# A change to a kernel

A Trainium2 kernel in raw Bass. Each change is traced through the code before it is run; then its result is given, and at the end why.

## The inputs

From the reference program:

~~~python
D_MODEL = 1024
BATCH = 1
SEQ = 512
DEPTH = 2
DEC_BATCH = 8
DEC_SEQ = 4
PAST_LEN = 4096
PAGE_SIZE = 128
N_EVEN = (DEPTH + 1) // 2
N_ODD = DEPTH // 2
N_VMIX = max(N_ODD - 1, 0)
MIX_A = D_MODEL // 2
H_A = 4
DV_A = MIX_A // H_A
DK_A = DV_A // 2
KA_DIM = H_A * DK_A
GK_RANK = 16
GK_NORM = 16.0
MIX_B = D_MODEL - MIX_A
H_B = 4
DV_B = MIX_B // H_B
N_B = 128
KB_DIM = H_B * N_B
SPLIT_SIZES = (KA_DIM, KA_DIM, MIX_A, MIX_A, GK_RANK, KB_DIM, KB_DIM, MIX_B, MIX_B)
IN_EVEN = sum(SPLIT_SIZES)
CHUNK = 64
LB_FLOOR = 1e-20
N_C = 64
H_C = D_MODEL // N_C
D_DECAY_LORA = 64
D_AAA_LORA = 64
D_MV_LORA = 32
D_GATE_LORA = 128
FFN_DIM = -(-8 * D_MODEL // (3 * 256)) * 256
PLE_DIM = 256
RMS_EPS = 1e-6
GN_EPS = 64e-5
kernel_name = 'gla_hgrn2_rwkv7_hybrid_step'
~~~

The reference program's inputs, by name, type and shape:

~~~text
x_prompt: float32 [1, 512, 1024]
x_sample: float32 [8, 4, 1024]
p_prompt: float32 [2, 1, 512, 256]
p_sample: float32 [2, 8, 4, 256]
state_gla: float32 [1, 8, 4, 64, 128]
state_hgrn: float32 [1, 8, 4, 128, 128]
state_rwkv: float32 [1, 8, 16, 64, 64]
state_shift: float32 [1, 8, 1024]
norm_mix: float32 [2, 1024]
norm_ffn: float32 [2, 1024]
norm_ple: float32 [2, 1024]
norm_final: float32 [1024]
w_in_even: float32 [1, 1024, 3600]
w_gk2: float32 [1, 16, 256]
b_gk: float32 [1, 256]
gla_norm: float32 [1, 128]
hgrn_gamma: float32 [1, 512]
hgrn_norm: float32 [1, 128]
w_out_even: float32 [1, 1024, 1024]
rw_mu: float32 [1, 6, 1024]
rw_wr: float32 [1, 1024, 1024]
rw_wk: float32 [1, 1024, 1024]
rw_wv: float32 [1, 1024, 1024]
rw_wo: float32 [1, 1024, 1024]
rw_w0: float32 [1, 1024]
rw_w1: float32 [1, 1024, 64]
rw_w2: float32 [1, 64, 1024]
rw_a0: float32 [1, 1024]
rw_a1: float32 [1, 1024, 64]
rw_a2: float32 [1, 64, 1024]
rw_v0: float32 [0, 1024]
rw_v1: float32 [0, 1024, 32]
rw_v2: float32 [0, 32, 1024]
rw_g1: float32 [1, 1024, 128]
rw_g2: float32 [1, 128, 1024]
rw_kk: float32 [1, 1024]
rw_ka: float32 [1, 1024]
rw_rk: float32 [1, 16, 64]
rw_lnw: float32 [1, 1024]
rw_lnb: float32 [1, 1024]
w_ffn_gate: float32 [2, 1024, 2816]
w_ffn_up: float32 [2, 1024, 2816]
w_ffn_down: float32 [2, 2816, 1024]
w_ple: float32 [2, 256, 1024]
w_ple_gate: float32 [2, 1024, 1024]
~~~

## The kernel

This version passes the check below. Parts that the changes do not touch are left out, as marked.

~~~python
from contextlib import ExitStack
import numpy as np
import concourse.bass as bass
from concourse import mybir
F32 = mybir.dt.float32
F32R = mybir.dt.float32r
ACT = mybir.ActivationFunctionType
ALU = mybir.AluOpType
ds = bass.ds
P = 128
D = 1024
KT = D // P
# ... lines 13 to 44 left out
    def at(self, step):
        if self.known is not None:
            return self.sem, self.known[self.name, step]
        return self.sem, 1
# ... lines 49 to 51 left out
VCOL = {}
# ... lines 53 to 64 left out
    return np.concatenate(masks + [scan_resets(CE), p // ST == np.arange(NB)[None, :]], 1).astype(np.float32)
def scan_resets(chunk):
    t = np.arange(T)
    keep = np.where(t < TP, t % chunk != 0, t % ST != 0)
    return np.broadcast_to(keep, (P, T))
def odd_tables():
    p, t = np.arange(P)[:, None], np.arange(CO)[None, :]
    s = p % CO
    same_head = p // NC == np.arange(P)[None, :] // NC
    halves = []
    for level in range(1, 6):
        m = 1 << (level - 1)
        halves.append((s // (2 * m) == t // (2 * m)) & (s % (2 * m) < m) & (t % (2 * m) >= m))
    prompt = [s < t, s <= t]
    sample = [(s < t) & (s // ST == t // ST), (s <= t) & (s // ST == t // ST)]
    head = [(2 * k + p // NC) == np.arange(HC)[None, :] for k in range(KT)]
    batch = [s // ST == np.arange(NB)[None, :]]
    return np.concatenate([scan_resets(CO), same_head] + halves + prompt + sample + head + batch, 1).astype(np.float32)
def head_spread():
    return (np.arange(HC)[:, None] == np.arange(D)[None, :] // NC).astype(np.float32)
TABC = 1104
def trunk(nc, a, o, known, seen, stop=99):
    ctx = ExitStack()
    with ctx:
        def sb(name, shape, dt=F32):
            return ctx.enter_context(nc.sbuf_tensor(name, shape, dt))
        def sem(name):
            return ctx.enter_context(nc.semaphore(name))
        class Section:
            def __init__(self, name):
                def signal(by):
                    return Signal(sem(f"{name}_{by}"), f"{name}_{by}", seen, known)
                self.pe, self.act, self.dve = signal("pe"), signal("act"), signal("dve")
                self.pool, self.dma = signal("pool"), signal("dma")
        hT = sb("hT", [P, KT, T])
        xs_byte = (nc.sbuf_base + 31) // 32 * 32
        xs = sb("x_split", [P, 2 * KT * T], F32R)
        xh = xs[:, 0:KT * T].rearrange("p (k t) -> p k t", k=KT)
        xl = xs[:, KT * T:2 * KT * T].rearrange("p (k t) -> p k t", k=KT)
        raw = sb("w_raw", [P, 2, FT * P])
        wh = sb("w_head", [P, 2, FT * P], F32R)
        wl = sb("w_rest", [P, 2, FT * P], F32R)
        ident = sb("ident", [P, P])
        ones = sb("ones", [P, P])
        vec = sb("vectors", [P, 2, P])
        eps = sb("epsilons", [P, 3])
        eps_rms, eps_gn, bias17 = eps[:, 0:1], eps[:, 1:2], eps[:, 2:3]
        tab = sb("tables", [P, TABC])
        MIXC = 30016
        mix_byte = (nc.sbuf_base + 31) // 32 * 32
        mix = sb("mix", [P, MIXC])
        ps = ctx.enter_context(nc.psum_tensor("ps", [P, 8, 512], F32))
        def col(name, i=0):
            half, at, _ = VCOL[name]
            return vec[:, half, at + i:at + i + 1]
        raw_in = [sem("slabA_loaded"), sem("slabB_loaded")]
        head_ok = [sem("slabA_head"), sem("slabB_head")]
        rest_ok = [sem("slabA_rest"), sem("slabB_rest")]
        mm_ok = [sem("productA"), sem("productB")]
        bank_free = [sem("banksA_read"), sem("banksB_read")]
        x_free = sem("input_tile_read")
        def W(name, layer):
            return a[name][layer]
        w_in = W("w_in_even", 0)
        stages = {}
        order = []
        def stage(name, n, units):
            stages[name] = (n, units)
            order.append(name)
        X = (xh, xl)
        stage("v_a", 2, [(w_in, EVEN_IN["v_a"], 256, 0, KT, X), (w_in, EVEN_IN["v_a"] + 128, 256, 0, KT, X)])
        stage("i_b", 2, [(w_in, EVEN_IN["i_b"], 256, 0, KT, X), (w_in, EVEN_IN["i_b"] + 128, 256, 0, KT, X)])
        stage("gk", 1, [(w_in, EVEN_IN["gk"], 0, 0, KT, X)])
        for name, n in (("f_b", 2), ("k_a", 1), ("q_a", 1), ("q_b", 2), ("g_a", 2), ("g_b", 2)):
            stage(name, n, [(w_in, EVEN_IN[name], 256, 0, KT, X), (w_in, EVEN_IN[name] + 128, 256, 0, KT, X)])
        stage("w_out", 4, [(W("w_out_even", 0), 0, 256, 0, KT, X), (W("w_out_even", 0), 128, 256, 0, KT, X)])
        base = mix_byte
        hid = nc.alloc_sbuf_tensor_at("hidden_split", [P, 2, FT, T], F32R, offset=base)
        ple = nc.alloc_sbuf_tensor_at("ple_split", [P, 2, PLE // P, T], F32R, offset=base + 4 * 2 * FT * T)
        MIXF = 2 * FT * T + 2 * (PLE // P) * T
        PLEW = 17600
        plew = nc.alloc_sbuf_tensor_at("ple_weight_split", [P, 2, PLE // P, D], F32R, offset=base + 4 * PLEW)
        plew_raw = nc.alloc_sbuf_tensor_at("ple_weight_raw", [P, PLE // P, D], F32, offset=base + 4 * 24000)
        def tail_stages(i):
            for half in range(2):
                c = half * FT * P
                stage(f"up{i}{half}", FT, [(W("w_ffn_gate", i), c, 128, 0, KT, X), (W("w_ffn_up", i), c, 128, 0, KT, X)])
                stage(f"down{i}{half}", 4, [(W("w_ffn_down", i), 0, 256, c, FT, (hid[:, 0], hid[:, 1])),
                                            (W("w_ffn_down", i), 128, 256, c, FT, (hid[:, 0], hid[:, 1]))])
# ... lines 154 to 161 left out
        stage("rw_o", 4, [(W("rw_wo", 0), 0, 256, 0, KT, X), (W("rw_wo", 0), 128, 256, 0, KT, X)])
        tail_stages(1)
        used = {}
# ... lines 165 to 179 left out
        def sp_stage(sp, name):
            n, units = stages[name]
            def load(i):
                for s, (w, c, step, row, kt, _) in enumerate(units):
# ... lines 184 to 190 left out
                with sp.Fori(0, n) as i:
                    load(i)
            else:
                for i in range(n):
                    load(i)
        def act_head(act, name, s, i):
            use, kt = used[name][s] + i, stages[name][1][s][4]
            act.wait_ge(raw_in[s], 16 * use + 16)
            act.wait_ge(mm_ok[s], use)
            act.activation(wh[:, s, 0:kt * P], raw[:, s, 0:kt * P], ACT.Copy).then_inc(head_ok[s], 1)
        def dve_rest(dve, name, s, i):
            use, kt = used[name][s] + i, stages[name][1][s][4]
            dve.wait_ge(head_ok[s], use + 1)
            dve.tensor_tensor(wl[:, s, 0:kt * P], raw[:, s, 0:kt * P], wh[:, s, 0:kt * P].bitcast(F32),
                              ALU.subtract).then_inc(rest_ok[s], 1)
        def ahead(split, eng, name, s, i, last):
            if not last:
                split(eng, name, s, i + 1)
                return
            at = order.index(name) + 1
            while at < len(order) and len(stages[order[at]][1]) <= s:
                at += 1
            if at < len(order):
                split(eng, order[at], s, 0)
        def unit_products(pe, name, i, s, ready=None, freed=False):
            _, _, _, _, kt, (uh, ul) = stages[name][1][s]
            use = used[name][s] + i
            pe.wait_ge(head_ok[s], use + 1)
            pe.wait_ge(rest_ok[s], use + 1)
            pe.wait_ge(bank_free[s], use)
            for k in range(kt):
                if ready is not None:
                    ready(pe, k)
                for w, x, first in ((wh, uh, True), (wh, ul, False), (wl, uh, False)):
                    for h in range(2):
                        mm = pe.matmul(ps[:, 2 * s + h, 0:TH], w[:, s, k * P:(k + 1) * P],
                                       x[:, k, h * TH:(h + 1) * TH], start=first and k == 0,
                                       stop=k == kt - 1 and w is wl)
# ... lines 229 to 234 stand in the diff
                for s in range(len(units)):
                    unit_products(pe, name, i, s, freed=freed and last and s == len(units) - 1)
            first = 0
            if ready is not None:
                for s in range(len(units)):
                    unit_products(pe, name, 0, s, ready if s == 0 else None, freed and n == 1)
                first = 1
            each(pe, n, name, products, first)
        def out2(s):
            return ps[:, 2 * s:2 * s + 2, 0:TH]
        def two(ap):
            return ap.rearrange("p (h t) -> p h t", h=2)
        def cols(at, *shape):
            n = int(np.prod(shape))
            ap = mix[:, at:at + n]
            if len(shape) == 2:
                return ap.rearrange("p (a b) -> p a b", a=shape[0])
            if len(shape) == 3:
                return ap.rearrange("p (a b c) -> p a b c", a=shape[0], b=shape[1])
            return ap
        xtok = cols(0, 5, D)
        vrow = cols(5 * D, 2, P)
        vT = cols(0, KT, T)
        gate = cols(8 * T, KT, T)
        qq = cols(16 * T, KTILES, T)
        kk = cols(22 * T, KTILES, T)
        lg = cols(28 * T, KTILES, T)
        vtok = cols(34 * T, 5, D)
        ktok = cols(34 * T + 5 * D, 5, KTILES * P)
        soft = cols(34 * T + 5 * D, KTILES, T)
        pT = cols(34 * T + 5 * D + 5 * KTILES * P, 8, 5, CE)
        qk = cols(0, LEVELS, T)
        ee = cols(LEVELS * T, 2, T)
        oT = cols(22 * T, KT, T)
        sq = cols(34 * T, 2, T)
        rstd = cols(36 * T, 2, T)
        nrm = cols(38 * T, 2, T)
        lrT = cols(34 * T + 5 * D, T)
        wgk2 = cols(34 * T + 5 * D + 3300, HA * DKA)
        lbs = cols(34 * T + 5 * D + 5 * KTILES * P + 2500, 40)
        alias = nc.alloc_sbuf_tensor_at("even_scratch", [P, 8704], F32, offset=xs_byte)
# ... lines 276 to 434 left out
        E3 = Section("even_scores")
# ... lines 436 to 598 left out
        def pool_scores(pool):
            pool.wait_ge(*E2.dve.at(f"b{KTILES - 1}"))
            for n, (kt, level) in enumerate(steps):
# ... lines 602 to 604 left out
                if n >= 2:
                    pool.wait_ge(*E3.dve.at(f"qk{n - 2}"))
                pool.tensor_tensor(e[:, :, 0, :], mid, b[:, :, 0, :], ALU.subtract)
                pool.tensor_tensor(e[:, :, 1, :], b[:, :, 1, :], mid, ALU.subtract).then_inc(*E3.pool.done(f"e{n}"))
            for kt in range(KTILES):
                b, e = lg[:, kt, :], ee[:, kt % 2, :]
                if kt >= 2:
                    pool.wait_ge(*E3.dve.at(f"kh{kt - 2}"))
                else:
                    pool.wait_ge(*E3.dve.at(f"qk{len(steps) - 2 + kt}"))
# ... lines 615 to 618 left out
                ins.then_inc(*E3.pool.done(f"eh{kt}"))
        def dve_scores(dve):
            dve.wait_ge(mm_ok[0], used["w_out"][0])
            dve.wait_ge(mm_ok[1], used["w_out"][1])
            dve.wait_ge(*E2.dve.at(f"b{KTILES - 1}"))
            def factors(n):
                kt, level = steps[n]
                e, z = halves_of(ee[:, n % 2, :], level), halves_of(qk[:, level - 1, :], level)
                dve.wait_ge(*E3.act.at(f"e{n}"))
                if kt > 0:
                    dve.wait_ge(*E3.pe.at(f"g{heads_of[kt - 1][-1]}"))
                dve.tensor_tensor(z[:, :, 0, :], e[:, :, 0, :], halves_of(kk[:, kt, :], level)[:, :, 0, :], ALU.mult)
                dve.tensor_tensor(z[:, :, 1, :], e[:, :, 1, :], halves_of(qq[:, kt, :], level)[:, :, 1, :],
                                  ALU.mult).then_inc(*E3.dve.done(f"qk{n}"))
            def masked(j):
                h = jobs[j][1]
                b0 = 4 * (j % 2)
                dve.wait_ge(*E3.pe.at(f"g{h}"))
                if j > 0:
                    dve.wait_ge(*E3.dve.at(f"ps{jobs[j - 1][1]}"))
                for q in range(4):
# ... lines 640 to 643 left out
                    if q == 3:
                        dve.wait_ge(*E3.dve.at(f"a{h}_1"))
                    dve.tensor_tensor(out.rearrange("p (l c t) -> p l c t", l=nl, c=4),
                                      ps[:, b0 + q, 0:nl * 256].rearrange("p (l c t) -> p l c t", l=nl, c=4), m,
                                      ALU.mult).then_inc(*E3.dve.done(f"m{h}_{q}"))
                    if q > 0:
                        dve.wait_ge(*E3.dve.at(f"m{h}_{q}"))
                        if q > 1:
                            dve.wait_ge(*E3.dve.at(f"a{h}_{q - 1}"))
                        dve.tensor_tensor(mt[:, 0, 0:nl * 256], mt[:, 0, 0:nl * 256], out, ALU.add).then_inc(
                            *E3.dve.done(f"a{h}_{q}"))
                dve.wait_ge(*E3.dve.at(f"a{h}_3"))
                dve.tensor_tensor(pT[:, h, 0:4, :], mt[:, 0, 0:256].rearrange("p (c t) -> p c t", c=4),
                                  mt[:, 0, 256:512].rearrange("p (c t) -> p c t", c=4), ALU.add).then_inc(
                    *E3.dve.done(f"p{h}"))
                dve.tensor_tensor(mt[0:TS, 1, 0:96].rearrange("p (l t) -> p l t", l=3),
                                  ps[0:TS, b0 + 3, 256:352].rearrange("p (l t) -> p l t", l=3),
                                  lvmask[0:TS, 0:3, 0:TS], ALU.mult).then_inc(*E3.dve.done(f"s{h}"))
                dve.wait_ge(*E3.dve.at(f"s{h}"))
                dve.tensor_tensor(mt[0:TS, 1, 0:32], mt[0:TS, 1, 0:32], mt[0:TS, 1, 32:64], ALU.add).then_inc(
                    *E3.dve.done(f"s2{h}"))
                dve.wait_ge(*E3.dve.at(f"s2{h}"))
                dve.tensor_tensor(pT[0:TS, h, 4, 0:TS], mt[0:TS, 1, 0:32], mt[0:TS, 1, 64:96], ALU.add).then_inc(
                    *E3.dve.done(f"ps{h}"))
# ... lines 668 to 680 left out
            for kt in range(KTILES):
                b, e = lg[:, kt, :], ee[:, kt % 2, :]
                dve.wait_ge(*E3.act.at(f"eq{kt}"))
                dve.tensor_tensor(kk[:, kt, :], kk[:, kt, :], e, ALU.mult).then_inc(*E3.dve.done(f"kh{kt}"))
                dve.tensor_tensor(qq[:, kt, :], qq[:, kt, :], b, ALU.mult)
                dve.tensor_copy(ebl[:, kt, 0:NCE], b[:, 0:TP].rearrange("p (n c) -> p n c", c=CE)[:, :, CE - 1])
                dve.tensor_copy(ebl[:, kt, NCE:NCE + NB], b[:, TP:T].rearrange("p (n c) -> p n c", c=ST)[:, :, ST - 1]
                                ).then_inc(*E3.dve.done(f"qh{kt}"))
        def act_scores(act):
            for n in range(len(steps)):
                act.wait_ge(*E3.pool.at(f"e{n}"))
                w = span(steps[n][1])
                act.activation(ee[:, n % 2, 0:w], ee[:, n % 2, 0:w], ACT.Exp).then_inc(*E3.act.done(f"e{n}"))
            for kt in range(KTILES):
                act.wait_ge(*E3.pool.at(f"eh{kt}"))
                act.activation(ee[:, kt % 2, :], ee[:, kt % 2, :], ACT.Exp)
                act.activation(lg[:, kt, :], lg[:, kt, :], ACT.Exp).then_inc(*E3.act.done(f"eq{kt}"))
        def pe_scores(pe):
            for s in range(2):
                pe.wait_ge(bank_free[s], used["w_out"][s])
            pe.wait_ge(*E2.dve.at("qb"))
            pe.wait_ge(*E2.dve.at("kb3"))
            for j, (kt, h) in enumerate(jobs):
                _, r0, dk = rows(h)
                b0 = 4 * (j % 2)
                if j >= 2:
                    pe.wait_ge(*E3.dve.at(f"ps{jobs[j - 2][1]}"))
                for level in range(LEVELS + 1):
                    left = kk[r0:r0 + dk, kt, :] if level == 0 else qk[r0:r0 + dk, level - 1, :]
                    right = qq[r0:r0 + dk, kt, :] if level == 0 else left
                    if level:
                        pe.wait_ge(*E3.dve.at(f"qk{steps.index((kt, level))}"))
                    for c in range(NCE):
                        at = (level % 2) * 256 + (c // 2) * CE
                        mm = pe.matmul(ps[64 * (c % 2):64 * (c % 2) + CE, b0 + level // 2, at:at + CE],
                                       left[:, c * CE:(c + 1) * CE], right[:, c * CE:(c + 1) * CE],
                                       start=True, stop=True)
                    if level <= 2:
                        at = 256 + 32 * level
                        pe.matmul(ps[0:TS, b0 + 3, at:at + TS], left[:, TP:T], right[:, TP:T], start=True, stop=True)
                mm.then_inc(*E3.pe.done(f"g{h}"))
        gla_out, hgrn_out, out_sem = sem("gla_sample_out"), sem("hgrn_sample_out"), sem("outputs_out")
        prompt_out = sem("even_prompt_states_out")
        loads4 = [Signal(sem(f"even_states{i}"), f"even_states{i}", seen, known) for i in range(KTILES)]
# ... lines 725 to 735 stand in the diff
            pe.wait_ge(*E4.act.at(f"kt{KTILES - 1}"))
            pe.wait_ge(*E3.dve.at(f"qh{KTILES - 1}"))
            for c in range(NCE):
                b0 = 4 * (c % 2)
                r, tt = 64 * (c % 2), c // 2
                if c >= 2:
                    pe.wait_ge(*E4.act.at(f"o{c - 2}"))
                    pe.wait_ge(*E4.dve.at(f"s{c - 2}_{KTILES - 1}"))
                for h in range(8):
                    kt, r0, dk = rows(h)
                    mm = pe.matmul(ps[r0:r0 + dk, b0 + 1 + kt // 4, (kt % 4) * DV:(kt % 4 + 1) * DV],
                              ktok[r:r + CE, tt, kt * P + r0:kt * P + r0 + dk],
                              vtok[r:r + CE, tt, h * DV:(h + 1) * DV], start=True, stop=True)
                mm.then_inc(*E4.pe.done(f"s{c}"))
                for h in range(8):
                    mm = pe.matmul(ps[:, b0, h * CE:(h + 1) * CE], vtok[r:r + CE, tt, h * DV:(h + 1) * DV],
                                   pT[r:r + CE, h, tt, :], start=h == 0, stop=c == 0, skip_group_check=True)
                if c > 0:
                    even, odd = [0, 2], [1, 3]
                    for i, h in enumerate((even if r == 0 else odd) + [4, 5, 6, 7] + (odd if r == 0 else even)):
                        kt, r0, dk = rows(h)
                        pe.wait_ge(*E4.dve.at(f"s{c - 1}_{kt}"))
                        if i == 6:
                            pe.wait_ge(*E4.pe.at(f"rows{c}"))
                        mm = pe.matmul(ps[:, b0, h * CE:(h + 1) * CE], state[c % 2][r0:r0 + dk, kt, :],
                                       qq[r0:r0 + dk, kt, c * CE:(c + 1) * CE], start=False, stop=True,
                                       skip_group_check=True)
                        if i == 5:
                            mm.then_inc(*E4.pe.done(f"rows{c}"))
                mm.then_inc(*E4.pe.done(f"o{c}"))
            pe.wait_ge(*E4.act.at(f"o{NCE - 1}"))
            pe.wait_ge(*E4.dve.at(f"s{NCE - 1}_{KTILES - 1}"))
            for kt in range(KTILES):
                b0 = 4 * (kt % 2)
                pe.wait_ge(*loads4[kt].at(f"ss{kt}"))
                if kt >= 2:
                    pe.wait_ge(*E4.dve.at(f"ss{kt - 2}"))
                for h in heads_of[kt]:
                    _, r0, dk = rows(h)
                    pe.wait_ge(*E4.pool.at(f"vx{h}"))
                    for g in range(2):
                        mm = pe.matmul(ps[r0:r0 + dk, b0 + g, :], ktok[0:TS, 4, kt * P + r0:kt * P + r0 + dk],
# ... lines 778 to 780 left out
                for h in heads_of[kt]:
                    _, r0, dk = rows(h)
# ... lines 783 to 791 left out
        def act_chunks(act):
            for j in range(KTILES):
                b0 = 2 * (j % 4)
# ... lines 795 to 797 left out
                act.activation(ktok[:, 0:4, j * P:(j + 1) * P], ps[:, b0, :].rearrange("p (c k) -> p c k", c=4),
                               ACT.Copy)
                act.activation(ktok[0:TS, 4, j * P:(j + 1) * P], ps[0:TS, b0 + 1, 0:P], ACT.Copy).then_inc(
# ... lines 801 to 805 left out
            act.wait_ge(*E4.dve.at(f"s{NCE - 1}_{KTILES - 1}"))
# ... lines 807 to 815 left out
        def dve_chunks(dve):
            for c in range(NCE):
                b0 = 4 * (c % 2)
                for kt in range(KTILES):
                    src = ps[:, b0 + 1 + kt // 4, (kt % 4) * DV:(kt % 4 + 1) * DV]
                    dve.wait_ge(*E4.pe.at(f"s{c}"))
                    if c == 0:
                        dve.tensor_copy(state[1][:, kt, :], src).then_inc(*E4.dve.done(f"s{c}_{kt}"))
                        continue
                    dve.wait_ge(*E4.dve.at(f"s{c - 1}_{kt}"))
                    if c > 1:
                        dve.wait_ge(*E4.pe.at(f"o{c - 1}"))
                    dve.scalar_tensor_tensor(out=state[(c + 1) % 2][:, kt, :], in0=state[c % 2][:, kt, :], scalar=ebl[:, kt, c:c + 1],
                                             in1=src, op0=ALU.mult, op1=ALU.add).then_inc(*E4.dve.done(f"s{c}_{kt}"))
            for kt in range(KTILES):
                b0 = 4 * (kt % 2)
# ... lines 832 to 838 left out
                dve.tensor_tensor(new, new, ps[:, b0:b0 + 2, :], ALU.add).then_inc(*E4.dve.done(f"ss{kt}"))
        def pool_chunks(pool):
            pool.wait_ge(mm_ok[0], used["w_out"][0])
            pool.wait_ge(mm_ok[1], used["w_out"][1])
# ... lines 843 to 853 left out
            pool.wait_ge(*E3.dve.at(f"ps{HA + HB - 1}"))
            pool.wait_ge(*E3.dve.at(f"qh{KTILES - 1}"))
# ... lines 856 to 956 left out
        out_even = add_stage("w_out", gate_ready, norm_f0)
# ... lines 958 to 975 left out
        def tail_of(i):
# ... lines 977 to 989 left out
            def pe_in(pe):
                pe.wait_ge(*S.dma.at("p"))
                for tt in range(5):
                    n = P if tt < 4 else TS
                    bank = 4 + tt if tt < 2 else 6 + tt % 2
                    if tt == 4:
                        pe.wait_ge(*S.dve.at("t2"))
                    for k in range(2):
                        mm = pe.transpose(ps[:, bank, k * n:(k + 1) * n], ptok[0:n, tt, k * P:(k + 1) * P],
                                          ident[0:n, 0:n])
                    mm.then_inc(*S.pe.done(f"t{tt}"))
            def dve_in(dve):
                for tt in range(5):
                    n = P if tt < 4 else TS
                    bank = 4 + tt if tt < 2 else 6 + tt % 2
                    dve.wait_ge(*S.pe.at(f"t{tt}"))
                    dve.tensor_copy(pf[:, :, tt * P:tt * P + n],
                                    ps[:, bank, 0:2 * n].rearrange("p (k t) -> p k t", k=2)).then_inc(
# ... lines 1008 to 1011 left out
                dve.wait_ge(*S.act.at("wh"))
                dve.tensor_tensor(plew[:, 1, :, :], plew_raw[:, :, :], plew[:, 0, :, :].bitcast(F32), ALU.subtract).then_inc(
                    *S.dve.done("wl"))
            def act_split(act):
# ... lines 1016 to 1018 left out
                act.activation(plew[:, 0, :, :], plew_raw[:, :, :], ACT.Copy).then_inc(*S.act.done("wh"))
# ... lines 1020 to 1153 left out
        small = nc.alloc_sbuf_tensor_at("odd_small", [P, 8704], F32, offset=xs_byte)
# ... lines 1155 to 1158 left out
        quad = nc.alloc_sbuf_tensor_at("odd_quad", [P, 8704], F32, offset=xs_byte)
# ... lines 1160 to 1179 left out
        def act_mix2(act):
# ... lines 1181 to 1186 left out
            for i in range(KT):
                act.wait_ge(*O0.pe.at(f"w2{i}"))
                b0 = 2 * (i % 2)
                if i >= 2:
                    act.wait_ge(*O0.dve.at(f"a{i - 2}"))
                act.activation(two((t1, t2)[i % 2]), ps[:, b0:b0 + 2, 0:TH], ACT.Sigmoid, bias=col("rw_w0", i)).then_inc(
                    *O0.act.done(f"w{i}"))
                act.wait_ge(*O0.pe.at(f"a2{i}"))
                act.activation(two((e1, e2)[i % 2]), ps[:, 4 + b0:6 + b0, 0:TH], ACT.Sigmoid, bias=col("rw_a0", i)).then_inc(
# ... lines 1196 to 1237 left out
        def pe_mix(pe):
# ... lines 1239 to 1253 left out
            for i in range(KT):
                b0 = 2 * (i % 2)
                if i >= 2:
                    pe.wait_ge(*O0.act.at(f"a{i - 2}"))
                for w, x, b, name in ((w2, lw_, b0, "w2"), (a2, la_, 4 + b0, "a2")):
# ... lines 1259 to 1454 left out
        def spots(q):
            js, _, ncp, _ = quad_shape(q)
            return [(2 * par + g, cp, g, i) for cp in range(ncp) for i in range(KT) for par in range(min(2, len(js)))
                    for g in range(2)]
        def level_count(q):
            return 5 if q < QUADS else 2
        def blocks(ap, q):
            js, pr, ncp, _ = quad_shape(q)
            return ap[0:pr, 0:256 * ncp].rearrange("p (c t) -> p c t", t=CO)
        def at_block(ap, tile, cp, i):
            c = (cp * KT + i) * CO
            return ap[32 * tile:32 * tile + 32, c:c + CO]
        vus = [vu, mix[:, 21760:23808].rearrange("p (c g i v) -> p c g i v", c=2, g=2, i=KT)]
        scs = [sc, quad[:, 2048:4096].rearrange("p (c g i t) -> p c g i t", c=2, g=2, i=KT)]
        xTs = [xT, mix[:, 23808:24320]]
        kb_by_token = mix[:, 0:8704].rearrange("p (i n c) -> p i n c", i=KT, n=NCO)
        kb_sample = mix[:, 24320:25344].rearrange("p (i g c) -> p i g c", i=KT, g=2)
        read_by = {}
        def key_rows(q, cp, i, g):
            return kb_by_token[:, i, 4 * q + 2 * cp + g, :] if q < QUADS else kb_sample[:, i, g, :]
        def parts_of(q):
            ncp = quad_shape(q)[2]
            parts = [("sc", (cp, g), "dve") for cp in range(ncp) for g in range(2)]
            parts += [("vt", 0, "act"), ("vt", 1, "dve")]
            keys = [("kt", j, "act") for j in range(2 * ncp)]
            for level in range(2, level_count(q) + 1):
                parts.append(("P", level, "act"))
                parts += keys[0:1]
                parts.append(("X", level, "dve"))
                parts += keys[1:2]
                keys = keys[2:]
            if q >= 3:
                parts += [("st", b, "dve" if b % 2 else "act") for b in range(4 * q - 12, 4 * q - 8)]
            if q == QUADS:
                parts.append(("rts", 0, "dve"))
            return [(kind, x, by, k % 2) for k, (kind, x, by) in enumerate(parts)]
        def part_name(q, kind, x):
            return {"sc": lambda: f"sc{q}{x[0]}{x[1]}", "st": lambda: f"st{x}", "rts": lambda: "rts"}.get(
# ... lines 1493 to 1501 stand in the diff
            for kind, x, by, bank in parts_of(q):
                if bank in read_by:
                    pe.wait_ge(*read_by[bank]())
# ... lines 1505 to 1513 stand in the diff
                elif kind == "vt":
                    for i in range(4):
                        mm = pe.transpose(out[0:nt, i * P:(i + 1) * P], vF[:, 4 * x + i, q * P:q * P + nt], ident[:, :])
                elif kind == "kt":
                    n = 4 * q + 2 * (x // 2)
                    for i in range(4):
# ... lines 1520 to 1530 stand in the diff
                                       at_block(xTs[q % 2], tile, cp, i), start=True, stop=True)
                elif kind == "st":
                    r = slice(64 * (x % 2), 64 * (x % 2) + 64)
                    pe.wait_ge(slot_in[x % 2], 16 * (x // 2 + 1))
                    for i in range(KT):
                        mm = pe.transpose(out[:, i * NC:(i + 1) * NC], lio[r, i * P:(i + 1) * P], ident[r, r])
                else:
                    pe.wait_ge(*O2.act.at("st6"))
                    pe.wait_ge(*O2.dve.at("st7"))
                    for b in range(NB):
                        for i in range(KT):
                            for g in range(2):
                                r = slice(64 * g, 64 * g + 64)
                                o2 = out[r, i * 64:(i + 1) * 64].rearrange("p (s t) -> p s t", s=2)
                                mm = pe.matmul(o2[:, :, b * ST:(b + 1) * ST], hs[r, i, b, :],
                                               qr[r, i, NCO - 1, :, b * ST:(b + 1) * ST], start=True, stop=True)
                mm.then_inc(*O2.pe.done(part_name(q, kind, x)))
                read_by[bank] = lambda by=by, q=q, kind=kind, x=x: taken(by, q, kind, x)
                yield
        def act_prepare(act, q):
            js, pr, ncp, nt = quad_shape(q)
            for kind, x, by, bank in parts_of(q):
                if by == "act":
                    name = part_name(q, kind, x)
                    act.wait_ge(*O2.pe.at(name))
                    if kind == "vt":
                        for j in js:
                            act.activation(
                                vus[q % 2][64 * (j % 2):64 * (j % 2) + 32, j // 2, :, 0:4, :].rearrange("p g i v -> p i g v"),
                                ps[32 * j:32 * j + 32, bank, :].rearrange("p (i g v) -> p i g v", i=4, g=2),
                                ACT.Copy).then_inc(*O2.act.done(name if j == js[-1] else f"vt{q}_{j}"))
                    elif kind == "kt":
                        half = slice(4 * (x % 2), 4 * (x % 2) + 4)
                        n = 4 * q + 2 * (x // 2)
                        dst = kb_by_token[0:pr, half, n:n + 2, :] if q < QUADS else kb_sample[0:pr, half, :, :]
                        act.activation(dst, ps[0:pr, bank, :].rearrange("p (i g c) -> p i g c", i=4, g=2),
                                       ACT.Copy).then_inc(*O2.act.done(name))
                    elif kind == "P":
                        act.activation(pp[0:pr, 0:256 * ncp], ps[0:pr, bank, 0:256 * ncp], ACT.Copy).then_inc(
                            *O2.act.done(name))
                    else:
                        act.activation(hs[:, :, x, :], ps[:, bank, :].rearrange("p (i v) -> p i v", i=KT),
                                       ACT.Copy).then_inc(*O2.act.done(name))
                yield
        def dve_prepare(dve, q):
            js, pr, ncp, nt = quad_shape(q)
# ... lines 1577 to 1580 left out
            if q == 0:
                for k in range(4):
                    r = slice(32 * k, 32 * k + 32)
# ... lines 1584 to 1586 left out
            for kind, x, by, bank in parts_of(q):
                if by == "dve":
                    name = part_name(q, kind, x)
                    dve.wait_ge(*O2.pe.at(name))
                    if kind == "sc":
                        dve.tensor_tensor(scs[q % 2][0:pr, x[0], x[1], :, :],
                                          ps[0:pr, bank, :].rearrange("p (i t) -> p i t", i=KT),
                                          scm[0:pr, q // QUADS, :].unsqueeze(1).to_broadcast([pr, KT, 64]),
                                          ALU.mult).then_inc(*O2.dve.done(name))
                        if x == (ncp - 1, 1):
                            dve.wait_ge(*O2.dve.at(name))
                            for par in range(min(2, len(js))):
                                for g in range(2):
                                    k = 2 * par + g
                                    mm = dve.tensor_copy(
                                        aT[32 * k:32 * k + 32, 0:256 * ncp].rearrange("p (c i t) -> p c i t", c=ncp, i=KT),
                                        scs[q % 2][64 * par + 32:64 * par + 64, 0:ncp, g, :, 0:CO])
                            mm.then_inc(*O2.dve.done(f"aT{q}"))
                            dve.wait_ge(*O2.dve.at(f"aT{q}"))
                            dve.tensor_tensor(blocks(bT, q), blocks(aT, q), halving(1), ALU.mult).then_inc(
                                *O2.dve.done(f"b{q}1"))
                            dve.wait_ge(*O2.dve.at(f"b{q}1"))
                            dve.tensor_tensor(blocks(xTq, q), id32[0:pr].unsqueeze(1).to_broadcast([pr, nb, CO]),
                                              blocks(bT, q), ALU.subtract).then_inc(*O2.dve.done(f"X{q}1"))
                            next_level(dve, q, 2)
                    elif kind == "vt":
                        for j in js:
                            dve.tensor_copy(
                                vus[q % 2][64 * (j % 2):64 * (j % 2) + 32, j // 2, :, 4:8, :].rearrange("p g i v -> p i g v"),
                                ps[32 * j:32 * j + 32, bank, :].rearrange("p (i g v) -> p i g v", i=4, g=2)).then_inc(
                                *O2.dve.done(name if j == js[-1] else f"vt{q}_{j}"))
                    elif kind == "X":
                        dve.tensor_tensor(xTq[0:pr, 0:32 * nb], xTq[0:pr, 0:32 * nb], ps[0:pr, bank, 0:32 * nb],
                                          ALU.subtract).then_inc(*O2.dve.done(name))
                        if x < level_count(q):
                            next_level(dve, q, x + 1)
                    elif kind == "st":
                        dve.tensor_copy(hs[:, :, x, :], ps[:, bank, :].rearrange("p (i v) -> p i v", i=KT)).then_inc(
                            *O2.dve.done(name))
                    else:
                        dve.tensor_copy(rts, ps[:, bank, :].rearrange("p (i s t) -> p i s t", i=KT, s=2)).then_inc(
                            *O2.dve.done(name))
                yield
        def next_level(dve, q, level):
            _, pr, ncp, _ = quad_shape(q)
            dve.wait_ge(*O2.dve.at(f"X{q}{level - 1}"))
            dve.transpose(xx[0:pr, 0:256 * ncp], xTs[q % 2][0:pr, 0:256 * ncp])
            dve.tensor_tensor(blocks(bT, q), blocks(aT, q),
                              lvO[0:pr, level - 1, :].unsqueeze(1).to_broadcast([pr, 8 * ncp, CO]), ALU.mult).then_inc(
                *O2.dve.done(f"b{q}{level}"))
        def go_on(preparation, n):
            for _ in range(n):
                next(preparation, None)
        def pe_chunk(pe, q, j, preparation):
            n, cp, par = 4 * q + j, j // 2, j % 2
            vu, sc, xT = vus[q % 2], scs[q % 2], xTs[q % 2]
            if j == 0:
# ... lines 1644 to 1652 stand in the diff
            mm.then_inc(*O2.pe.done(f"av{n}" if n else "R0"))
# ... lines 1654 to 1678 stand in the diff
                for g in range(2):
                    rows_g = slice(rb + 32 * g, rb + 32 * g + 32)
# ... lines 1681 to 1687 stand in the diff
            if not sample:
                for i in range(KT):
                    for g in range(2):
                        mm = pe.matmul(ps[64 * g:64 * g + 64, 7, i * NC:(i + 1) * NC],
                                       key_rows(q, cp, i, g)[r], vu[r, cp, g, i, :], start=True, stop=True)
                mm.then_inc(*O2.pe.done(f"H{n}"))
            for i in range(KT):
                for g in range(2):
                    mm = pe.matmul(ps[64 * g:64 * g + 64, 6, i * CO:(i + 1) * CO], vu[r, cp, g, i, :],
# ... lines 1697 to 1702 stand in the diff
            for j in quad_shape(q)[0]:
                n, rb, cp = 4 * q + j, 64 * (j % 2), j // 2
                act.wait_ge(*O2.pe.at(f"R{n}"))
                act.activation(rb_[rb:rb + 32, 0, :, :], ps[rb:rb + 32, 2, :].rearrange("p (i v) -> p i v", i=KT),
                               ACT.Copy).then_inc(*O2.act.done(f"R{n}"))
                go_on(preparation, 2)
                act.wait_ge(*O2.pe.at(f"U{n}"))
                act.activation(vu[rb + 32:rb + 64, cp, 0, :, :],
                               ps[rb + 32:rb + 64, 4, :].rearrange("p (i v) -> p i v", i=KT), ACT.Copy,
                               scale=-1.0).then_inc(*O2.act.done(f"U{n}"))
                go_on(preparation, 1)
                act.wait_ge(*O2.pe.at(f"o{n}"))
                act.activation(qr[:, :, n, 0, :], ps[:, 6, 0:256].rearrange("p (i t) -> p i t", i=KT),
                               ACT.Copy).then_inc(*O2.act.done(f"o{n}"))
                go_on(preparation, 2)
        def dve_chunks_odd(dve, q, preparation):
            vu = vus[q % 2]
            for j in quad_shape(q)[0]:
                n, rb, cp = 4 * q + j, 64 * (j % 2), j // 2
                dve.wait_ge(*O2.pe.at(f"R{n}"))
                dve.tensor_copy(rb_[rb + 32:rb + 64, 1, :, :],
                                ps[rb + 32:rb + 64, 3, :].rearrange("p (i v) -> p i v", i=KT)).then_inc(
                    *O2.dve.done(f"R{n}"))
                go_on(preparation, 2)
                dve.wait_ge(*O2.pe.at(f"U{n}"))
                dve.tensor_scalar(vu[rb + 32:rb + 64, cp, 1, :, :],
                                  ps[rb + 32:rb + 64, 5, :].rearrange("p (i v) -> p i v", i=KT), -1.0, None,
                                  ALU.mult).then_inc(*O2.dve.done(f"U{n}"))
                go_on(preparation, 1)
                if q == QUADS:
                    continue
                dve.wait_ge(*O2.pe.at(f"H{n}"))
                total = ps[:, 7, :].rearrange("p (i v) -> p i v", i=KT)
                if n > 0:
                    dve.tensor_tensor(hst, hst, total, ALU.add).then_inc(*O2.dve.done(f"h{n}"))
                    dve.wait_ge(*O2.dve.at(f"h{n}"))
                    total = hst
                by4 = lambda ap: ap.rearrange("p (s i) v -> p s i v", s=2)
                dve.tensor_tensor(by4(hst), by4(total), wc[:, :, :, n:n + 1].to_broadcast([P, 2, 4, NC]), ALU.mult).then_inc(
# ... lines 1742 to 1750 left out
        def pe_new_states(pe):
            for k, (g, i) in enumerate(heads2):
                bank = i % 2
# ... lines 1754 to 1756 left out
                pe.matmul(ps[64 * g:64 * g + 64, bank, :], kb_sample[0:64, i, g, :],
                          vux2[k % 2], start=True, stop=True).then_inc(*O2.pe.done(f"ns{k}"))
            for b in range(NB + 1):
                b0 = 2 + 2 * (b % 2)
# ... lines 1761 to 1765 left out
                for i in range(KT):
                    src = hs[:, i, b, :] if b < NB else hst[:, i, :]
                    mm = pe.transpose(ps[0:64, b0 + i // 4, (i % 4) * P:(i % 4 + 1) * P], src, ident[:, :])
# ... lines 1769 to 1819 left out
        gate_w = nc.alloc_sbuf_tensor_at("gate_w_split", [P, 2, D], F32R, offset=mix_byte)
        spread_r = nc.alloc_sbuf_tensor_at("head_spread_r", [P, D], F32R, offset=mix_byte + 4 * 7488)
        gate_x = nc.alloc_sbuf_tensor_at("gate_x_split", [P, 4, T], F32R, offset=mix_byte + 4 * 23808)
# ... lines 1823 to 1855 left out
        def pe_ogate(pe):
# ... lines 1857 to 1874 left out
            for i in range(KT):
# ... lines 1876 to 1880 left out
                tile = slice(i * P, (i + 1) * P)
                for h in range(2):
                    half = slice(h * TH, (h + 1) * TH)
                    pe.matmul(ps[:, h, 0:TH], spread_r[0:HC, tile], s16h[:, half], start=True, stop=False)
                    pe.matmul(ps[:, h, 0:TH], spread_r[0:HC, tile], s16l[:, half], start=False, stop=True)
                for h in range(2):
                    half = slice(h * TH, (h + 1) * TH)
# ... lines 1888 to 1937 left out
        out_odd = add_stage("rw_o", o_ready, norm_f1)
# ... lines 1939 to 1975 left out
        ] + tail_parts[0] + [
            dict(sync=lambda e: [sp_stage(e, n) for n in order[order.index("rw_r"):order.index("rw_o") + 1]]),
        ] + odd_parts + odd_late + [
            dict(sync=lambda e: [sp_stage(e, n) for n in order[order.index("rw_o") + 1:]]),
# ... lines 1980 to 1983 left out
        with nc.Block() as block:
            @block.sync
            def _(sp):
# ... lines 1987 to 1990 left out
            def _(pe):
# ... lines 1992 to 1995 left out
            def _(act):
# ... lines 1997 to 2000 left out
            def _(dve):
# ... lines 2002 to 2005 left out
            def _(pool):
# ... lines 2007 to 2021 left out
def build(new_core, shapes, stop=99):
    known = None
    for _ in range(2):
# ... lines 2025 to 2030 left out
def kernel(**inputs):
# ... lines 2032 to 2038 left out
    return tuple(r.results[0][f"out_{n}"] for n, _ in _OUTS)
~~~

## The check

Each version is built for the chip and then run in the instruction-level simulator with its race detector on. The run must end, and the outputs must be finite and agree with the reference within bounds. A version can fail by a data race, a semaphore race, a deadlock, NaN or inf, wrong values, a read of memory that it has not written, or a refusal by the build. The simulator fills memory that was never written with NaN and refuses most reads of bytes that still belong to an earlier tile. The race detector takes semaphore waits and drains, with what follows from them, as order. Queue order serves between TensorE's matmuls and transposes, except in the row-tile case below; on another engine it does not order a compute instruction's write after an earlier compute instruction's read, whatever the distance. It also counts as data races, when nothing orders them, two engines on one PSUM bank and 32-partition quadrant, reads included; two matmuls from different row tiles of one tiling mode into one bank and quadrant; and two Pool instructions in which different Q7 cores both read or both write the same 16 partitions, the cores being counted from each operand's start partition. A wait on an engine's compute instruction covers its earlier compute instructions. Most reads of SBUF or PSUM bytes last written under another tensor's name are refused, padding included.

## Change 1, to the kernel above

~~~diff
--- before.py
+++ after.py
@@ -229,6 +229,10 @@
                 if freed and k < kt - 1:
                     mm.then_inc(x_free, 1)
             mm.then_inc(mm_ok[s], 1)
+        spare_w, spare_x = wh[:, 0, 0:P], wh[:, 0, P:P + 512]
+        def spare_products(pe, bank, n):
+            for _ in range(n):
+                pe.matmul(ps[:, bank, :], spare_w, spare_x, start=True, stop=True)
         def pe_stage(pe, name, ready=None, freed=False):
             n, units = stages[name]
             def products(i, last):
@@ -725,11 +729,14 @@
         def pe_chunks(pe):
             for j in range(KTILES):
                 b0 = 2 * (j % 4)
-                pe.wait_ge(*E3.dve.at(f"kh{j}"))
                 if j < 4:
                     pe.wait_ge(*E3.dve.at(f"ps{HA + HB - 1}"))
                 else:
                     pe.wait_ge(*E4.act.at(f"kt{j - 4}"))
+                if j == 0:
+                    pe.wait_ge(head_ok[0], used["w_out"][0] + 1)
+                spare_products(pe, b0, 4)
+                pe.wait_ge(*E3.dve.at(f"kh{j}"))
                 for c in range(4):
                     pe.transpose(ps[:, b0, c * P:(c + 1) * P], kk[:, j, c * P:(c + 1) * P], ident[:, :])
                 pe.transpose(ps[0:TS, b0 + 1, 0:P], kk[:, j, TP:T], ident[:, :]).then_inc(*E4.pe.done(f"kt{j}"))
@@ -1493,9 +1500,11 @@
                 kind, lambda: f"{kind}{q}{x}")()
         def taken(by, q, kind, x):
             return (O2.act if by == "act" else O2.dve).at(part_name(q, kind, x))
+        spare = {"bank": 4}
         def pe_prepare(pe, q):
             js, pr, ncp, nt = quad_shape(q)
             if q == 0:
+                pe.wait_ge(head_ok[0], used["rw_o"][0] + 1)
                 for s in range(2):
                     pe.wait_ge(bank_free[s], used["rw_o"][s])
                 pe.wait_ge(*O1.dve.at("s16"))
@@ -1505,9 +1514,9 @@
                 out = ps[:, bank, :]
                 if kind == "sc":
                     cp, g = x
-                    for par in range(min(2, len(js))):
-                        n = 4 * q + 2 * cp + par
-                        for i in range(KT):
+                    for i in range(KT):
+                        for par in range(min(2, len(js))):
+                            n = 4 * q + 2 * cp + par
                             mm = pe.matmul(out[64 * par:64 * par + 64, i * 64:(i + 1) * 64],
                                            kb[64 * g:64 * g + 64, i, n, :, :], qr[64 * g:64 * g + 64, i, n, :, :],
                                            start=True, stop=True)
@@ -1520,11 +1529,13 @@
                         mm = pe.transpose(out[0:pr, i * P:(i + 1) * P], kb[:, 4 * (x % 2) + i, n:n + (pr // 64), :, :],
                                           ident[:, :])
                 elif kind == "P":
+                    spare_products(pe, spare["bank"], 1 if q else 4)
                     pe.wait_ge(*O2.dve.at(f"b{q}{x}"))
                     for tile, cp, g, i in spots(q):
                         mm = pe.matmul(at_block(out, tile, cp, i), at_block(bT, tile, cp, i), at_block(xx, tile, cp, i),
                                        start=True, stop=True)
                 elif kind == "X":
+                    spare_products(pe, spare["bank"], 1 if q else 4)
                     pe.wait_ge(*O2.act.at(f"P{q}{x}"))
                     for tile, cp, g, i in spots(q):
                         mm = pe.matmul(at_block(out, tile, cp, i), at_block(pp, tile, cp, i),
@@ -1644,9 +1655,10 @@
                 pe.wait_ge(*O2.act.at(f"kt{q}{2 * quad_shape(q)[2] - 1}"))
                 pe.wait_ge(*O2.dve.at(f"X{q}{level_count(q)}"))
                 pe.wait_ge(*O2.dve.at(f"vt{q}1"))
+                spare_products(pe, 4, 16)
             rb, sample = 64 * par, q == QUADS
-            for g in range(2):
-                for i in range(KT):
+            for i in range(KT):
+                for g in range(2):
                     mm = pe.matmul(ps[rb + 32 * g:rb + 32 * g + 32, 2 + g, i * NC:(i + 1) * NC],
                                    sc[rb:rb + 32, cp, g, i, 0:CO], vu[rb:rb + 32, cp, g, i, :],
                                    start=i == 0, stop=False, skip_group_check=True)
@@ -1654,25 +1666,27 @@
             if sample:
                 pe.wait_ge(*O2.dve.at("rts"))
             if n > 0:
+                spare_products(pe, 4, 2)
                 pe.wait_ge(*O2.dve.at(f"H{n - 1}"))
                 pe.wait_ge(*O2.act.at(f"o{n - 1}"))
             if n > 0:
                 pe.wait_ge(*O2.pe.at(f"av{n}"))
-                for g in range(2):
-                    r = slice(64 * g, 64 * g + 64)
-                    for i in range(KT):
+                for i in range(KT):
+                    for g in range(2):
+                        r = slice(64 * g, 64 * g + 64)
                         w = rts[r, i, 0, :] if sample else qr[r, i, n, 0, :]
                         x = ident[r, r] if sample else hst[r, i, :]
                         mm = pe.matmul(ps[rb + 32 * g:rb + 32 * g + 32, 2 + g, i * NC:(i + 1) * NC], w, x, start=False,
                                        stop=True, skip_group_check=True)
                 mm.then_inc(*O2.pe.done(f"R{n}"))
-                for g in range(2):
-                    r = slice(64 * g, 64 * g + 64)
-                    for i in range(KT):
+                for i in range(KT):
+                    for g in range(2):
+                        r = slice(64 * g, 64 * g + 64)
                         w = ident[r, r] if sample else hst[r, i, :]
                         x = rts[r, i, 1, :] if sample else qr[r, i, n, 1, :]
                         pe.matmul(ps[r, 6, i * CO:(i + 1) * CO], w, x, start=i == 0, stop=False, skip_group_check=True)
             go_on(preparation, 2)
+            spare_products(pe, 4, 2)
             pe.wait_ge(*O2.act.at(f"R{n}"))
             pe.wait_ge(*O2.dve.at(f"R{n}"))
             for i in range(KT):
@@ -1681,7 +1695,9 @@
                     mm = pe.matmul(ps[rb + 32:rb + 64, 4 + g, i * NC:(i + 1) * NC], at_block(xT, 2 * par + g, cp, i),
                                    rb_[rows_g, g, i, :], start=True, stop=True)
             mm.then_inc(*O2.pe.done(f"U{n}"))
+            spare["bank"] = 7
             go_on(preparation, 1)
+            spare_products(pe, 7, 2)
             pe.wait_ge(*O2.act.at(f"U{n}"))
             pe.wait_ge(*O2.dve.at(f"U{n}"))
             r = slice(rb, rb + 64)
@@ -1697,6 +1713,7 @@
                                    sc[r, cp, g, i, CO:2 * CO], start=n == 0 and i == 0, stop=True,
                                    skip_group_check=True)
             mm.then_inc(*O2.pe.done(f"o{n}"))
+            spare["bank"] = 4
             go_on(preparation, 2)
         def act_chunks_odd(act, q, preparation):
             vu = vus[q % 2]
~~~

### Trace

1. The hunks in order.
 - Hunk 1 adds `spare_w = wh[:, 0, 0:P]`, `spare_x = wh[:, 0, P:P + 512]` and `spare_products`, which writes `ps[:, bank, :]`.
 - Hunk 2 (`pe_chunks`) moves the `kh{j}` wait down, adds a `head_ok[0]` wait at j = 0, and puts 4 spares into bank `b0` (0, 2, 4, 6).
 - Hunk 3 adds `spare = {"bank": 4}` and a `head_ok[0]` wait for `rw_o`.
 - Hunk 4 swaps the `sc` loops from par, i to i, par.
 - Hunk 5 puts 4 spares (1 for q > 0) before the `P` and `X` waits.
 - Hunk 6 puts 16 spares into bank 4 at j = 0 and swaps g, i in the first R phase (banks 2, 3).
 - Hunk 7 adds 2 spares into bank 4 when n > 0, swaps g, i in the second R phase and the bank 6 phase, and adds 2 spares before the `R{n}` waits.
 - Hunk 8 sets `spare["bank"]` to 7 after U and adds 2 spares into bank 7.
 - Hunk 9 sets it back to 4 after `o{n}`.

2. Operand legality. D_MODEL = 1024 gives FFN_DIM = 11·256 = 2816. `tail_stages` covers it in two halves of `FT * P` columns, so FT = 11 and a slab has 1408 columns. The spare reads columns 0..639. The stationary operand is [128, 128] and the moving operand [128, 512], both F32R. The output is [128, 512] fp32, which is one 2 KiB bank. The Trainium skill's PSUM page limits one matmul to one bank and 512 columns, and this meets it exactly.

3. Are `wh[:, 0, 0:640]` written before the read? `act_head` writes `wh[:, s, 0:kt * P]`, with kt = KT = 8 for `w_out` and `rw_o`, so 1024 columns, under the same name. The new waits are `head_ok[0] >= used["w_out"][0] + 1` and the same form for `rw_o`, which is that write's completion count. The aliases at `xs_byte` span 8704 words, and T = 544 gives 2·8·544 = 8704, exactly `xs`, so they do not reach `wh`.

4. Can the next head write overtake a spare? Head use+1 waits `mm_ok[0] >= use + 1`. PE raises that only at the end of the `w_out` or `rw_o` product, which comes after every spare in PE's program. The `dve_rest` access to `wh` is only a read. The write-after-read question closes on that `mm_ok` wait.

5. Can the new `head_ok` wait hang? `ahead` with `last` true splits `order[at], s, 0`, so the first head of `w_out` is made while the preceding stage ends. For the odd part, sync issues loads `rw_r` through `rw_o` before `odd_parts`. The callers of `ahead` are left out. The helper's form puts the head before the section, and that head needs only the raw load and older products. No printed line makes it wait on E4 or O2.

6. `pe_chunks` banks.
 - j = 0..3 use banks 0, 2, 4, 6 after `E3.dve ps7`, the last job's final masked result. Since the wait covers DVE's earlier instructions, every masked read of the score banks is done.
 - ACT in E3 works on `ee` and `lg`, which are SBUF.
 - j = 4 uses bank 0 after `E4.act kt0`, and j = 5 uses bank 2 after `kt1`. At j = 1 ACT may be reading banks 0 and 1 while the spare is in bank 2.
 - The transposes still follow `kh{j}` before reading `kk`. They overwrite the same bank from the same full row range in queue order.

7. Is bank 4 free at the first odd spare? The O0 code has ACT reading banks 4..7 in `act_mix2`, and O1's lines are left out. Parts for q = 0 are four `sc` (k = 0..3), `vt0` (k = 4, ACT), `vt1` (k = 5, DVE), then `P2` at k = 6 on bank 0. The `read_by` wait before the spare is therefore ACT's `vt00`, preceded by DVE `sc` waits. Those cover all earlier ACT and DVE work, so old readers of bank 4 are finished whatever O1 did.

8. Bank 4 inside the chunks. Its only reader is ACT at `U{n}`.
 - Chunk 0: 16 spares, R matmuls, `go_on(2)`, 2 spares, the U matmuls, then the bank switches to 7. No reader exists before U0.
 - After `pe.wait_ge(*O2.act.at("U0"))` and `o0`, the bank returns to 4, and ACT's read of bank 4 is complete.
 - Chunk 5: spares before the `H4` wait hit bank 4, and U4 was waited for in chunk 4.
 - Chunk 16: the same with U15.
 - Between the U matmuls and the U wait, both `go_on(1)` and the direct spares use bank 7. This closes on the position of `spare["bank"] = 7`.

9. Bank 7. Its reader is DVE for H.
 - n = 0: no H has been written, and step 7 covers older readers.
 - n = 5: `pe.wait_ge(*O2.dve.at("H4"))` precedes the spares. It covers `h4`, the direct PSUM read.
 - n = 16: H15 was waited for.
 - After the H matmuls no spare uses bank 7 until the next chunk's H wait, because `spare["bank"] = 4` is set before `go_on(preparation, 2)`.

10. Do spares damage accumulation? The PSUM page says a `first_mm` clears bits over the bank and written quadrants. Open groups live in banks 2, 3 and 6, and no spare reaches those during the odd chunks. U in banks 4 and 5, and H in bank 7, use `start=True` throughout, so the spare values are overwritten and the bits do not matter.

11. Does a 128-row spare before a 32-row U matmul in bank 4 form a row-tile race? The counted conflict needs different row tiles of one tiling mode. The spare's rows contain U's rows, and TensorE matmuls start and complete in program order by the skill's TensorE page. Successive U writes to one quadrant use the same row tile: `2 * par + g` with bank 4 + g and quadrant rb + 32. The order closes.

12. Swapped loops, first R phase. For i = 0, g = 0 writes bank 2 quadrant rb, and g = 1 writes bank 3 quadrant rb + 32. Each has its own `start` at i = 0, so no group clears another. In the second phase row tile g goes only into bank 2 + g. The change from 32-row to 64-row tiles may involve disjoint rows (rb = 64, g = 0), and `pe.wait_ge(*O2.pe.at(f"av{n}"))` is kept. `av{n}` sits on the last matmul, i = 7, g = 1, whose wait covers all earlier ones.

13. Swapped loops, bank 6. g = 0 writes partitions 0..63 and g = 1 writes 64..127, in disjoint quadrants, so alternating row tiles never meet in one bank and quadrant. Starts at i = 0 clear only their own two quadrants. The later `vu` matmuls, possibly from the other row tile, follow the U waits, whose chain starts after these matmuls. In `sc`, all matmuls of one part use row tile g and start fresh, and the final signal is still on the last one.

14. Weighing. No fault was found. The riskiest new access is the spare write that preparation places in a chunk-dependent bank. Bank 7 is closed by the `H{n - 1}` wait and bank 4 by the `U{n}` wait. What remains is the unseen call sites of `ahead` behind the new `head_ok` waits. The forecast is a pass.

Verdict before the run: it passes the check (chance of passing: 88 in 100).

### Result

The version passed the check. It also gave the right result on a Trainium2 chip.

## Why change 1 passed

A near version read memory that it had not written, or went out of bounds:

~~~text
RuntimeError: Attempt to read data for sbuf tensor spare_weights_53 (id: 21) accessed memory that's potentially conflicting with
  - ident (line 90, 
~~~

From that version to this one:

~~~diff
--- before.py
+++ after.py
@@ -105,5 +105,4 @@
         wh = sb("w_head", [P, 2, FT * P], F32R)
         wl = sb("w_rest", [P, 2, FT * P], F32R)
-        ident_byte = (nc.sbuf_base + 31) // 32 * 32
         ident = sb("ident", [P, P])
         ones = sb("ones", [P, P])
@@ -111,5 +110,4 @@
         eps = sb("epsilons", [P, 3])
         eps_rms, eps_gn, bias17 = eps[:, 0:1], eps[:, 1:2], eps[:, 2:3]
-        tab_byte = (nc.sbuf_base + 31) // 32 * 32
         tab = sb("tables", [P, TABC])
         MIXC = 30016
@@ -232,9 +230,8 @@
                     mm.then_inc(x_free, 1)
             mm.then_inc(mm_ok[s], 1)
-        spare_w = nc.alloc_sbuf_tensor_at("spare_weights", [P, P], F32R, offset=ident_byte)
-        spare_x = nc.alloc_sbuf_tensor_at("spare_input", [P, 512], F32R, offset=tab_byte)
+        spare_w, spare_x = wh[:, 0, 0:P], wh[:, 0, P:P + 512]
         def spare_products(pe, bank, n):
             for _ in range(n):
-                pe.matmul(ps[:, bank, :], spare_w[:, :], spare_x[:, :], start=True, stop=True)
+                pe.matmul(ps[:, bank, :], spare_w, spare_x, start=True, stop=True)
         def pe_stage(pe, name, ready=None, freed=False):
             n, units = stages[name]
@@ -737,4 +734,6 @@
                 else:
                     pe.wait_ge(*E4.act.at(f"kt{j - 4}"))
+                if j == 0:
+                    pe.wait_ge(head_ok[0], used["w_out"][0] + 1)
                 spare_products(pe, b0, 4)
                 pe.wait_ge(*E3.dve.at(f"kh{j}"))
@@ -1506,4 +1505,5 @@
             js, pr, ncp, nt = quad_shape(q)
             if q == 0:
+                pe.wait_ge(head_ok[0], used["rw_o"][0] + 1)
                 for s in range(2):
                     pe.wait_ge(bank_free[s], used["rw_o"][s])
~~~

The riskiest point is what the spare matmuls read. `spare_w, spare_x = wh[:, 0, 0:P], wh[:, 0, P:P + 512]` takes columns 0..639 of slab 0 under `wh`'s own name. For `w_out` and `rw_o`, `act_head` writes `wh[:, s, 0:kt * P]`, 1024 columns. PE waits `head_ok[0]` at `used["w_out"][0] + 1`, and later at `used["rw_o"][0] + 1`. The next head of slab 0 waits `mm_ok[0]`, which PE raises only after the spares.

The near version placed `spare_weights` at `ident_byte` and `spare_input` at `tab_byte`, over `ident` and `tab`. Nothing wrote those bytes under the new names, so the first read was refused. The message names `spare_weights` and `ident`; that `spare_input` over `tab` would be refused likewise is not run. The deciding rule, that most reads of bytes last written under another tensor's name are refused, comes from the check and the message.

The outputs stay safe because the `start=True` products in banks 4 and 7 overwrite the spare values, and in `pe_chunks` the four transposes overwrite all of bank `b0`. The readers of banks 4 and 7 are awaited before spares return there: `U{n}` for bank 4, `H{n - 1}` for bank 7.

The trace in hindsight. The forecast was right. Step 3 decided it, with step 4 for the later overwrite: the operands carry `wh`'s own name and are covered by the `head_ok` count. Step 5 rested on the left-out callers of `ahead`; the pass settles that the new `head_ok` waits are met. Step 6 took `ps7` as the last job without the printed job order, and step 7 took `quad_shape(0)` as giving four `sc` parts; the clean race check leaves no conflict from either. The bank tracing of steps 8 and 9 and the row-tile checks of steps 11 to 13 recount correctly against the printed loops.

To carry over. When filler matmuls are added whose result is discarded, check that their operands are read under the name that last wrote them, behind that write's semaphore, and that every reader of the filler's PSUM bank has been awaited.
